# A change to a kernel

A Trainium2 kernel in raw Bass. Each change is traced through the code before it is run; then its result is given, and at the end why.

## The inputs

From the reference program:

~~~python
D_MODEL = 1024
BATCH = 1
SEQ = 256
DEPTH = 1
HEAD_DIM = 64
SB_HEADS = 8
SB_WIDTH = SB_HEADS * HEAD_DIM
RG_BLOCKS = 4
RG_BLOCK_DIM = 64
RG_WIDTH = RG_BLOCKS * RG_BLOCK_DIM
CA_HEADS = 4
CA_WIDTH = CA_HEADS * HEAD_DIM
D_MIX = SB_WIDTH + RG_WIDTH + CA_WIDTH
D_IN = 3 * SB_WIDTH + 2 * RG_WIDTH + CA_WIDTH
IN_SPLITS = (SB_WIDTH, 2 * SB_WIDTH, 3 * SB_WIDTH, 3 * SB_WIDTH + RG_WIDTH, 3 * SB_WIDTH + 2 * RG_WIDTH)
MEM_LEN = 256
CONV_WIDTH = 4
LRU_C = 8.0
SB_BLOCK = 128
N_EXPERTS = 64
TOP_K = 8
N_GROUPS = 8
TOPK_GROUPS = 4
D_EXPERT = 256
D_SHARED = 256
ROUTED_SCALE = 2.5
RMS_EPS = 1e-6
kernel_name = 'hybrid_stickbreak_rglru_memxattn_moe'
_drawn_inputs = setup_inputs
def setup_inputs(seed: int = 0) -> dict:
    key = jax.random.key(seed)
    ks = jax.random.split(key, 28)
    f = jnp.float32
    L = DEPTH
    def nrm(k, shape, fan_in):
        return jax.random.normal(k, shape, f) * fan_in ** -0.5
    def gain(k, shape):
        return 1.0 + 0.02 * jax.random.normal(k, shape, f)
    def small(k, shape):
        return 0.02 * jax.random.normal(k, shape, f)
    u = jax.random.uniform(ks[11], (L, RG_WIDTH), f, 0.9, 0.999)
    a0 = u ** (1.0 / LRU_C)
    lru_lambda = jnp.log(a0) - jnp.log1p(-a0)
    return {
        'x': jax.random.normal(ks[0], (BATCH, SEQ, D_MODEL), f),
        'mem': jax.random.normal(ks[1], (BATCH, MEM_LEN, D_MODEL), f),
        'norm_mix_g': gain(ks[2], (L, D_MODEL)),
        'norm_mem_g': gain(ks[3], (L, D_MODEL)),
        'w_in': nrm(ks[4], (L, D_MODEL, D_IN), D_MODEL),
        'conv_w': nrm(ks[5], (L, CONV_WIDTH, RG_WIDTH), CONV_WIDTH),
        'conv_b': small(ks[6], (L, RG_WIDTH)),
        'w_rgate': nrm(ks[7], (L, RG_BLOCKS, RG_BLOCK_DIM, RG_BLOCK_DIM), RG_BLOCK_DIM),
        'b_rgate': small(ks[8], (L, RG_WIDTH)),
        'w_igate': nrm(ks[9], (L, RG_BLOCKS, RG_BLOCK_DIM, RG_BLOCK_DIM), RG_BLOCK_DIM),
        'b_igate': small(ks[10], (L, RG_WIDTH)),
        'lru_lambda': lru_lambda,
        'w_mem_kv': nrm(ks[12], (L, D_MODEL, 2 * CA_WIDTH), D_MODEL),
        'q_norm_g': gain(ks[13], (L, HEAD_DIM)),
        'k_norm_g': gain(ks[14], (L, HEAD_DIM)),
        'g_out_sb': gain(ks[15], (L, SB_WIDTH)),
        'g_out_rg': gain(ks[16], (L, RG_WIDTH)),
        'g_out_ca': gain(ks[17], (L, CA_WIDTH)),
        'w_out': nrm(ks[18], (L, D_MIX, D_MODEL), D_MIX),
        'norm_ffn_g': gain(ks[19], (L, D_MODEL)),
        'w_router': nrm(ks[20], (L, D_MODEL, N_EXPERTS), D_MODEL),
        'router_bias': 0.01 * jax.random.normal(ks[21], (L, N_EXPERTS), f),
        'w_gate_e': nrm(ks[22], (L, N_EXPERTS, D_MODEL, D_EXPERT), D_MODEL),
        'w_up_e': nrm(ks[23], (L, N_EXPERTS, D_MODEL, D_EXPERT), D_MODEL),
        'w_down_e': nrm(ks[24], (L, N_EXPERTS, D_EXPERT, D_MODEL), D_EXPERT),
        'w_gate_sh': nrm(ks[25], (L, D_MODEL, D_SHARED), D_MODEL),
        'w_up_sh': nrm(ks[26], (L, D_MODEL, D_SHARED), D_MODEL),
        'w_down_sh': nrm(ks[27], (L, D_SHARED, D_MODEL), D_SHARED),
    }
def setup_inputs(seed=0):
    import zlib
    import numpy as np
    out = dict(_drawn_inputs(seed))
    spreads = {}
    factors = {'b_rgate': 3.591, 'b_igate': 2.779}
    for name, (base, spread) in spreads.items():
        noise = np.random.default_rng([zlib.crc32(name.encode()), seed]).standard_normal(out[name].shape)
        drawn = base * np.exp(spread * noise) if base else spread * noise
        out[name] = __import__('jax').numpy.asarray(drawn.astype(out[name].dtype))
    for name, factor in factors.items():
        out[name] = (out[name] * factor).astype(out[name].dtype)
    return out
~~~

## The kernel

This version passes the check below. Parts that the changes do not touch are left out, as marked.

~~~python
import concourse.bass as bass
from concourse import mybir
from contextlib import ExitStack
def hybrid_decoder_layer(
    nc: bass.Bass,
    x, mem, norm_mix_g, norm_mem_g, w_in, conv_w, conv_b, w_rgate, b_rgate, w_igate, b_igate, lru_lambda,
    w_mem_kv, q_norm_g, k_norm_g, g_out_sb, g_out_rg, g_out_ca, w_out, norm_ffn_g, w_router, router_bias,
    w_gate_e, w_up_e, w_down_e, w_gate_sh, w_up_sh, w_down_sh, out,
):
    F32, F32R, BF16, I32 = mybir.dt.float32, mybir.dt.float32r, mybir.dt.bfloat16, mybir.dt.int32
    ALU = mybir.AluOpType
    ACT = mybir.ActivationFunctionType
    AX = mybir.AxisListType
    P = 128
    _, SEQ, D = x.shape
    NT = SEQ // P
    KD = D // P
    HD = 64
    SB, RG, CA = 512, 256, 256
    SB_HEADS, CA_HEADS = SB // HD, CA // HD
    NE, GROUPS, DE = w_router.shape[2], 8, w_gate_e.shape[3]
    EG = NE // GROUPS
# ... lines 23 to 68 stand in the diff
    o_A = o_ring + 96 * KB
    o_R = o_A + 32 * KB
    o_V = o_R + 24 * KB
    o_O = o_V + 16 * KB
    def at(name, offset, shape, dt=F32):
        return nc.alloc_sbuf_tensor_at(name, shape, dt, offset=offset)
    class Space:
        def __init__(self, offset):
            self.offset = offset
        def __call__(self, name, shape, dt=F32):
            t = at(name, self.offset, shape, dt)
            n = 1
            for s in shape[1:]:
# ... lines 82 to 91 stand in the diff
    hT = at("hT", o_ring + 48 * KB, [P, KD, SEQ])
    memT = at("memT", o_ring + 56 * KB, [P, KD, SEQ])
    hT_hi = at("hT_hi", o_ring + 16 * KB, [P, KD, SEQ], F32R)
    hT_lo = at("hT_lo", o_ring + 24 * KB, [P, KD, SEQ], F32R)
# ... lines 96 to 102 left out
    ca_sq = at("ca_sq", o_ring + 68 * KB, [P, 2, NT, CA])
    mem_in = at("mem_in", o_ring + 88 * KB, [P, NT, D])
    wA = [at(f"wA{g}", o_A + 8 * KB * g, [P, KD, 256]) for g in range(4)]
    wo = at("wo", o_A, [P, KD, D])
# ... lines 107 to 113 stand in the diff
    rg_i = r("rg_i", [P, 2, SEQ])
    rg_a = r("rg_a", [P, 2, SEQ])
# ... lines 116 to 120 left out
    xn2T = at("xn2T", o_R + 16 * KB, [P, KD, SEQ])
# ... lines 122 to 142 left out
    gate = r("gate", [P, 2, SEQ])
# ... lines 144 to 147 left out
    ov_xg = at("ov_xg", o_O + 8 * KB, [P, KD, P])
# ... lines 149 to 165 left out
    posv = rt("posv", [P, NT, NV])
    gatesv = rt("gatesv", [P, NT, NV, 2], F32R)
    perm = rt("perm", [NE, NV])
    ids = rt("ids", [1, NV], I32)
# ... lines 170 to 213 left out
    before = r("before", [P, NE])
# ... lines 215 to 218 left out
    MIX, MEM, GOUT, CW, CB, BR, BI, LAM, QN, KN = 0, 8, 16, 24, 32, 34, 36, 38, 40, 41
    with ExitStack() as ctx:
        ps = ctx.enter_context(nc.psum_tensor("ps", [P, 8, 512], F32))
        U, T, Y, ACC = 0, 1, (2, 3), (4, 5, 6, 7)
        (
            x_loaded, mem_loaded, vec_loaded, wg_loaded, wV_loaded, kv_loaded, wo_loaded, x1_loaded,
            gffn_loaded, rt_loaded, rb_loaded, consts, zeroed, ssq_act, std_act, xn_dve, vec_ps, vec_dve,
            xT_ps, xT_act, xT_dve, memT_ps, memT_act, memT_dve, unit_ps, unit_act, unit_dve, conv_dve, z_ps,
# ... lines 227 to 234 stand in the diff
            ca_rs_dve, gates_dve, ahi_act, alo_dve, whi_act, wlo_dve, yg_act, ysum_pool, g_rt_act,
        ) = [ctx.enter_context(nc.semaphore(name)) for name in """
            x_loaded mem_loaded vec_loaded wg_loaded wV_loaded kv_loaded wo_loaded x1_loaded gffn_loaded
            rt_loaded rb_loaded consts zeroed ssq_act std_act xn_dve vec_ps vec_dve xT_ps xT_act xT_dve
            memT_ps memT_act memT_dve unit_ps unit_act unit_dve conv_dve z_ps bc_act mask_pool w_dve
# ... lines 240 to 246 stand in the diff
            ca_rt_act ca_rs_dve gates_dve ahi_act alo_dve whi_act wlo_dve yg_act ysum_pool g_rt_act
# ... lines 248 to 255 stand in the diff
        walk = [("unit", n) for n in range(4)] + [("mem_norm", 0)] + [
            ("unit", 4), ("split_w", 0), ("unit", 5), ("split_w", 1), ("unit", 6), ("unit", 7), ("memT", 0)]
        for i in range(1, 15):
            walk.append(("unit", 7 + i))
# ... lines 260 to 270 left out
                       for g in gs for t in ts for half in range(2)]
        ACT_K, DVE_K = [0, 1, 4, 5], [2, 3, 6, 7]
# ... lines 273 to 290 stand in the diff
                if pick_parts[c] and pick_parts[c][-1][2] == g.width and g.v != FIXED:
                    pick_parts[c][-1][3] += g.n
                else:
                    pick_parts[c].append([g.column, g.v, g.width, g.n])
# ... lines 295 to 298 left out
        def copied(eng, c, step):
            if c == 0:
                eng.wait_ge(xg_act, step + 1)
            elif step % 2 == 0:
# ... lines 303 to 315 stand in the diff
                return w_in[0][:, c:c + n].rearrange("(k p) n -> p k n", p=P)
            sp.dma_start(x_in[:], x[0].rearrange("(t p) d -> p t d", p=P)).then_inc(x_loaded, 16)
            def rows(v, n):
                return v.rearrange("(a p) -> a p", a=n)
            at_row = 0
            for v, n in ((norm_mix_g[0], 8), (norm_mem_g[0], 8), (g_out_sb[0], 4), (g_out_rg[0], 2), (g_out_ca[0], 2),
                         (conv_w[0].rearrange("t c -> (t c)"), 8), (conv_b[0], 2), (b_rgate[0], 2), (b_igate[0], 2),
                         (lru_lambda[0], 2)):
                sp.dma_start(vecs[at_row:at_row + n, :], rows(v, n)).then_inc(vec_loaded, 16)
                at_row += n
            for i, v in enumerate((q_norm_g[0], k_norm_g[0])):
                for half in range(2):
                    sp.dma_start(vecs[QN + i:QN + i + 1, half * HD:(half + 1) * HD], rows(v, 1)).then_inc(vec_loaded, 16)
            for g in range(4):
                sp.dma_start(wA[g][:], cols(256 * g, 256)).then_inc(wA_loaded[g], 16)
            sp.dma_start(mem_in[:], mem[0].rearrange("(t p) d -> p t d", p=P)).then_inc(mem_loaded, 16)
            sp.dma_start(wV[:], cols(2 * SB, SB)).then_inc(wV_loaded, 16)
            for g in (2, 0, 1):
                if g == 0:
                    sp.dma_start(w_kv[:], w_mem_kv[0].rearrange("(k p) n -> p k n", p=P)).then_inc(kv_loaded, 16)
                sp.dma_start(wR[g][:], cols(3 * SB + 256 * g, 256)).then_inc(wR_loaded[g], 16)
            def expert(w, e, k):
                return w[0, e].rearrange("(p k) n -> p k n", k=k)
            def ranked(w, e, k):
                return w[0, bass.ds(e, 1)].rearrange("o (p k) n -> p (o k) n", k=k)
            def expert(w, e, k):
# ... lines 342 to 397 stand in the diff
                sp.wait_ge(gu_ps, 2 * NG)
                with nc.sync.Fori(0, n_more) as i:
# ... lines 400 to 413 stand in the diff
                    c = slice(half * 512, (half + 1) * 512)
# ... lines 415 to 417 left out
        def _(pool):
            chain = [0]
            def link(ins):
                chain[0] += 1
                ins.then_inc(pool_chain, 1)
                pool.wait_ge(pool_chain, chain[0])
# ... lines 424 to 481 left out
            diagonal(upper_off[:], -512.0, ALU.not_equal, 0, P).then_inc(order_pool, 1)
            pool.wait_ge(ysq_act, 4)
            link(pool.tensor_tensor(y_sq[:, 0:2, :], y_sq[:, 0:2, :], y_sq[:, 2:4, :], ALU.add))
            pool.tensor_tensor(y_sq[:, 0, :], y_sq[:, 0, :], y_sq[:, 1, :], ALU.add).then_inc(ysum_pool, 1)
            pool.wait_ge(unit_ps, 26)
            pool.dma_start(g_ffn[:], norm_ffn_g[0].partition_broadcast(P)).then_inc(gffn_loaded, 16)
            for k in (4, 6):
                pool.wait_ge(ysq_act, k + 2)
                pool.tensor_tensor(y_sq[:, k, :], y_sq[:, k, :], y_sq[:, k + 1, :], ALU.add).then_inc(ysum_pool, 1)
        @block.scalar
        def _(act):
            chain = [0]
            def link(ins):
                chain[0] += 1
                ins.then_inc(act_chain, 1)
                act.wait_ge(act_chain, chain[0])
# ... lines 498 to 522 left out
            def evac(n):
# ... lines 524 to 538 left out
                else:
                    dst, bias = (rg_r, BR) if n == 20 else (rg_i, BI)
# ... lines 541 to 694 left out
        def _(dve):
            chain = [0]
            def link(ins):
                chain[0] += 1
                ins.then_inc(dve_chain, 1)
                dve.wait_ge(dve_chain, chain[0])
# ... lines 701 to 738 left out
            def evac(n):
                dve.wait_ge(unit_ps, n + 1)
                b = ps[:, n % 4, :]
                if n < 8:
                    dst, src = qk[:, n, :], b[:, 0:SEQ]
                elif n < 10:
                    dst, src = v_sb[:, n - 8, :], b
                elif n < 12:
                    dst, src = ca_raw[:, 0, n - 10, :], b[:, 0:CA]
                elif n < 14:
                    link(nc.vector.tensor_copy(v_ca[:, n - 12, :], b[:, CA:2 * CA]))
                    dst, src = ca_raw[:, 1, n - 12, :], b[:, 0:CA]
                elif n < 16:
                    dst, src = xpad[:, n - 14, 3:3 + SEQ], b[:, 0:SEQ]
                elif n < 18:
                    dst, src = gate[:, n - 16, :], b[:, 0:SEQ]
# ... lines 755 to 931 left out
            def route(t):
# ... lines 933 to 948 left out
                nc.vector.tensor_scalar(picked[:, t, :], repl[:, t, :], HUGE, None, ALU.is_equal).then_inc(route_dve, 1)
            def shared_hidden(t):
                dve.wait_ge(s_sg_act, t + 1)
                nc.vector.tensor_tensor(s_h[:, t].rearrange("q k p -> q p k"), s_sg[:, t, :].rearrange("q (p k) -> q p k", k=KH),
                                        ps[:, 6 + t, DE:2 * DE].rearrange("q (p k) -> q p k", k=KH), ALU.mult).then_inc(s_h_dve, 1)
# ... lines 954 to 958 left out
            def low_part(t):
                dve.wait_ge(split_act, t + 1)
                dve.wait_ge(x2T_ps, 2 * t + 2)
                nc.vector.tensor_tensor(xlo[:, t], xn2[:, t], xhi[:, t].bitcast(F32), ALU.subtract).then_inc(split_dve, 1)
# ... lines 963 to 967 left out
            def shared_evac(t):
                dve.wait_ge(s_hT_ps, t + 1)
                nc.vector.tensor_copy(s_hT[:, :, t * P:(t + 1) * P],
                                      ps[:, 4 + t, 0:KH * P].rearrange("p (k q) -> p k q", k=KH)).then_inc(s_hT_dve, 1)
# ... lines 972 to 974 left out
            dve.wait_ge(route_dve, 2)
# ... lines 976 to 979 left out
            def build_pick(c):
                for column, v, width, n in pick_parts[c]:
                    for t in range(NT):
                        src = posm[:, t, v:v + n] if v < FIXED else posv[:, t, v - FIXED:v - FIXED + n]
                        nc.vector.tensor_tensor(
                            pick[c % 2][:, t, column:column + n * width].rearrange("p (e s) -> p e s", s=width),
                            iota1[:, 0:width].unsqueeze(1).to_broadcast([P, n, width]),
                            src.unsqueeze(2).to_broadcast([P, n, width]), ALU.is_equal).then_inc(pick_dve, 1)
            build_pick(0)
            dve.wait_ge(order_pool, 1)
            CNT, CNT_COL = NT * NE, 3 * NE + SEQ
            nc.vector.tensor_scalar(pos_T[:], ps[0:NE, T, 3 * NE:3 * NE + SEQ], 513.0, None, ALU.add).then_inc(perm_dve, 1)
# ... lines 992 to 997 left out
            nc.vector.tensor_scalar(perm[:], rank_row[:], rank[:], None, ALU.is_equal).then_inc(perm_dve, 1)
# ... lines 999 to 1004 left out
            def split_gates(dst, src):
                link(nc.vector.tensor_copy(dst[:, :, :, 0:1], src))
                nc.vector.tensor_tensor(dst[:, :, :, 1:2], src, dst[:, :, :, 0:1].bitcast(F32),
                                        ALU.subtract).then_inc(gates_dve, 1)
            split_gates(gates2, gatew[:].unsqueeze(3))
# ... lines 1010 to 1017 stand in the diff
                link(nc.vector.tensor_scalar(room[:, 0:1], rank[:], float(HALF), float(SLOTS // 2), ALU.is_lt, ALU.mult))
                for limit, cmp, more in ((2.0, ALU.is_lt, SLOTS), (float(NE - FIXED), ALU.is_ge, SLOTS // 2)):
                    link(nc.vector.tensor_scalar(room[:, 1:2], rank[:], limit, float(more), cmp, ALU.mult))
                    link(nc.vector.tensor_tensor(room[:, 0:1], room[:, 0:1], room[:, 1:2], ALU.add))
# ... lines 1022 to 1047 left out
            def slot_gates(dst, sem, n=2):
                for side in range(n):
                    rws = slice(side * P // n, (side + 1) * P // n)
                    nc.vector.reduce_sum(dst[rws], ps[rws, T, SEQ + 2 * side:SEQ + 2 * side + 2], AX.X).then_inc(sem, 1)
            def hidden(dst, sem):
                nc.vector.tensor_tensor(dst[:].rearrange("q k p -> q p k"), e_sg[:].rearrange("q (p k) -> q p k", k=KH),
                                        ps[:, U, DE:2 * DE].rearrange("q (p k) -> q p k", k=KH), ALU.mult).then_inc(sem, 1)
            def hidden_T(sem):
                nc.vector.tensor_copy(e_hT[:], ps[:, U, 0:2 * P].rearrange("p (k t) -> p k t", k=KH)).then_inc(sem, 1)
            def extra_pair(i):
                for side in range(2):
                    e = nc.vector.value_load(extra[0:1, bass.ds(2 * i + side, 1)], min_val=0, max_val=NE - 1)
                    first = nc.vector.value_load(extra[0:1, bass.ds(2 * i + (P + side), 1)], min_val=SLOTS // 2, max_val=SEQ)
# ... lines 1061 to 1065 left out
                nc.vector.tensor_copy(ov_xg[:, 4:8, :], ps[:, Y[1], :].rearrange("p (a b) -> p a b", a=4)).then_inc(ov_xg_dve, 1)
# ... lines 1067 to 1078 left out
            def group(g):
                if g is chunks[g.chunk][0] and g.chunk and len(g.steps):
                    dve.wait_ge(pt_ps, g.index)
# ... lines 1082 to 1085 left out
                dve.wait_ge(sg_act, g.index + 1)
# ... lines 1087 to 1089 left out
                for step in g.steps[1:]:
                    dve.wait_ge(gather_ps, STEPS * (g.chunk + 1) + step + 1)
                    nc.vector.tensor_copy(xg[(g.chunk + 1) % 2][:, 2 * step:2 * step + 2, :].rearrange("p k s -> p (k s)"),
                                          ps[:, Y[1], :]).then_inc(xg_dve, 1)
                dve.wait_ge(hT_ps, g.index + 1)
                hidden_T(hTs_dve)
                dve.wait_ge(S_act, g.index + 1)
# ... lines 1097 to 1101 left out
                if g.index == 1:
                    dve.wait_ge(gatev_ps, 1)
                    split_gates(gatesv, ps[:, U, 0:NT * NV].rearrange("p (t v) -> p t v", t=NT).unsqueeze(3))
                    nc.vector.tensor_copy(caps[:], ps[:, U, 2 * P:2 * P + NE]).then_inc(caps_dve, 1)
                dve.wait_ge(gslot_dve, gates_summed(g))
# ... lines 1107 to 1127 left out
        def _(pe):
            mm = nc.tensor.matmul
# ... lines 1130 to 1213 left out
            for kind, n in walk:
# ... lines 1215 to 1219 left out
                elif kind == "z":
# ... lines 1221 to 1230 left out
                    mm(ps[:, 4 + n % 2, P:NZ], q[:, P:SEQ], k, start=True, stop=True).then_inc(z_ps, 1)
# ... lines 1232 to 1260 left out
            def project(u, part=None):
# ... lines 1262 to 1266 left out
                chunks = ((0, 1, 2, 3), (4, 5), (6, 7))[g]
# ... lines 1268 to 1303 left out
            def router(t):
                pe.wait_ge(x2T_act, 1 + 2 * t)
                pe.wait_ge(x2T_dve, 1)
                for k in range(KD):
                    last = mm(ps[:, 4 + t, 0:NE], xn2T[:, k, t * P:(t + 1) * P], w_rt[:, k, :],
                              start=k == 0, stop=k == KD - 1)
# ... lines 1310 to 1316 stand in the diff
            def shared_transpose(t):
                pe.wait_ge(s_h_dve, t + 1)
                for kk in range(KH):
                    last = nc.tensor.transpose(ps[:, 4 + t, kk * P:(kk + 1) * P], s_h[:, t, kk, :], ident[:])
                last.then_inc(s_hT_ps, 1)
            def shared_down(t, half):
# ... lines 1323 to 1336 stand in the diff
            shared_gate_up(0, range(3, 4))
# ... lines 1338 to 1340 left out
            pe.wait_ge(route_dve, 2)
            pe.wait_ge(order_pool, 1)
# ... lines 1343 to 1356 left out
            def gather_step(c, step):
# ... lines 1358 to 1361 left out
                last.then_inc(gather_ps, 1)
            def permute():
                pe.wait_ge(perm_dve, 2)
# ... lines 1365 to 1367 left out
                mm(ps[0:1, U, 2 * P:2 * P + NV], row[0:NE, :], perm[:], start=True, stop=True).then_inc(perm_ps, 1)
            pe.wait_ge(split_dve, 2)
            pe.wait_ge(pick_dve, picks_built(0))
            for step in range(STEPS):
                if step >= 2:
                    copied(pe, 0, step - 2)
# ... lines 1374 to 1392 stand in the diff
                last.then_inc(sem, 1)
            def slots_T(picks, gate_cols, n, sem):
                for t in range(NT):
                    nc.tensor.transpose(ps[:, T, t * P:(t + 1) * P], picks(t).bitcast(F32), ident[:])
# ... lines 1397 to 1409 stand in the diff
                    for half in range(2):
                        for i, y in enumerate((hi, lo)):
                            last = mm(ps[:, ACC[2 * t + half], :], to_token[:, t * P:(t + 1) * P],
                                      y[:, half * 512:(half + 1) * 512], start=first and i == 0, stop=final and i == 1,
                                      skip_group_check=True)
# ... lines 1415 to 1421 stand in the diff
                        last = mm(ps[:, Y[k // 4], k % 4 * P:(k % 4 + 1) * P], part[:, t, k, :], ov_pick[:, t, :],
# ... lines 1423 to 1427 left out
                for side in range(2):
                    e = nc.tensor.value_load(extra[0:1, bass.ds(2 * i + side, 1)], min_val=0, max_val=NE - 1)
                    for t in range(NT):
                        last = mm(ps[:, T, SEQ + 2 * side:SEQ + 2 * side + 2], ov_pick[:, t, :],
                                  gates2[:, t, bass.ds(e, 1), :], start=t == 0, stop=t == NT - 1)
# ... lines 1433 to 1445 stand in the diff
                scatter(S[0], yhi, ylo, last_ps, final=True)
            def group(g):
                buf, c0 = pick[g.chunk % 2], g.column
                source = xg[g.chunk % 2]
                if g.index == TABLE:
                    pe.wait_ge(item_dve, 1)
                    pe.wait_ge(S_act, g.index)
                    pe.wait_ge(gslot_dve, gates_summed(groups[g.index - 1]))
# ... lines 1454 to 1456 left out
                if g.index:
                    pe.wait_ge(hTs_dve, g.index)
                if g.index == 0:
                    pe.wait_ge(ids_dve, 1)
                if g.index == 1:
                    pe.wait_ge(gateT_act, 1)
# ... lines 1463 to 1470 stand in the diff
                    pe.wait_ge(yhi_act, 2 * g.index)
                    pe.wait_ge(ylo_dve, 2 * g.index)
                if len(g.steps) and g is chunks[g.chunk][0]:
                    pe.wait_ge(pick_dve, picks_built(g.chunk + 1))
# ... lines 1475 to 1479 left out
                pe.wait_ge(h_dve, g.index + 1)
                hidden_T(e_h, hT_ps)
                if g.index == 0:
                    pe.wait_ge(gates_dve, 1)
# ... lines 1484 to 1488 left out
                if g.index == 0:
                    for t in range(NT):
                        shared_transpose(t)
                    pe.wait_ge(hTs_dve, 1)
                    for t in range(NT):
                        last = nc.tensor.transpose(ps[0:NE, U, t * P:(t + 1) * P], gatew[:, t, :], ident[:])
                    last.then_inc(gateT_ps, 1)
                else:
                    if g.index == 1:
                        pe.wait_ge(s_hT_dve, NT)
                    pe.wait_ge(S_act, g.index)
                    scatter(S[(g.index - 1) % 2], yhi, ylo, first=g.index == 1)
                if g.index == 1:
                    pe.wait_ge(hTs_dve, 2)
                    pe.wait_ge(room_dve, 1)
                    for t in range(NT):
# ... lines 1505 to 1520 stand in the diff
                group(g)
            pe.wait_ge(yhi_act, 2 * NG)
            pe.wait_ge(ylo_dve, 2 * NG)
            pe.wait_ge(S_act, NG)
# ... lines 1525 to 1532 left out
def kernel(**inputs):
# ... lines 1534 to 1539 left out
    for name in _INS:
        a = _np.ascontiguousarray(inputs[name])
        arrays[f"in_{name}"] = a
        args.append(nc.dram_tensor(f"in_{name}", a.shape, _mybir.dt.from_np(a.dtype), kind="ExternalInput").ap())
# ... lines 1544 to 1547 left out
~~~

## The check

Each version is built for the chip and then run in the instruction-level simulator with its race detector on. The run must end, and the outputs must be finite and agree with the reference within bounds. A version can fail by a data race, a semaphore race, a deadlock, NaN or inf, wrong values, a read of memory that it has not written, or a refusal by the build. The simulator fills memory that was never written with NaN and refuses most reads of bytes that still belong to an earlier tile. The race detector takes semaphore waits and drains, with what follows from them, as order. Queue order serves between TensorE's matmuls and transposes, except in the row-tile case below; on another engine it does not order a compute instruction's write after an earlier compute instruction's read, whatever the distance. It also counts as data races, when nothing orders them, two engines on one PSUM bank and 32-partition quadrant, reads included; two matmuls from different row tiles of one tiling mode into one bank and quadrant; and two Pool instructions in which different Q7 cores both read or both write the same 16 partitions, the cores being counted from each operand's start partition. A wait on an engine's compute instruction covers its earlier compute instructions. Most reads of SBUF or PSUM bytes last written under another tensor's name are refused, padding included.

## Change 1, to the kernel above

~~~diff
--- before.py
+++ after.py
@@ -23,46 +23,51 @@
     KH = DE // P
     SLOTS = 64
     FIXED, HALF, TABLE = 6, 30, 8
-    STEPS, SHARED = KD // 2, 3
+    STEPS, SHARED = KD // 2, 11
     EPS = 1e-6
     HUGE = 3.0e38
     SCALE = HD ** -0.5
-    RING = 5
+    CELLS = 16
     WARM_UP = 8
     class Group:
-        def __init__(self, width, v, experts, new, last):
-            self.width, self.v, self.experts, self.new, self.last = width, v, experts, new, last
-            self.n = P // width
-    pairs, quads = list(range(2, HALF, 2)), list(range(HALF, NE - FIXED, 4))
-    plan = [("pair", None)] * (FIXED // 2) + [("quad", quads.pop(0)), ("quad", quads.pop(0)), ("wide", 0)]
-    while pairs or quads:
-        plan += [("pair", pairs.pop(0)) for _ in range(min(3, len(pairs)))]
-        plan += [("quad", quads.pop(0))]
-    groups, rank_of, v_wide, n_entry = [], [], None, 1
-    for kind, r in plan:
-        n = 4 if kind == "quad" else 2
-        entries = list(range(n_entry, n_entry + n))
-        n_entry += n
-        v = FIXED + len(rank_of) if r is not None else entries[0] - 1
-        groups.append(Group(P // n, v, entries, True, kind != "wide"))
-        if r is not None:
-            rank_of += [r + i for i in range(n)]
-        if kind == "wide":
-            v_wide = v + 2
-            groups.append(Group(P // n, v_wide, entries, False, True))
-            rank_of += [r + i for i in range(n)]
+        def __init__(self, width, v, experts):
+            self.width, self.v, self.experts, self.n = width, v, experts, P // width
+    singles, pairs, quads = [0, 1], list(range(2, HALF, 2)), list(range(HALF, NE - FIXED, 4))
+    kinds = ["pair"] * (FIXED // 2) + ["quad"] * 2 + (["pair"] * 3 + ["quad", "single"]) * 2 + (["pair"] * 3 + ["quad"]) * 2
+    kinds += ["pair"] * 2 + ["quad"]
+    groups, rank_of = [], []
+    for i, kind in enumerate(kinds):
+        n = {"single": 1, "pair": 2, "quad": 4}[kind]
+        entries = [sum(g.n for g in groups) + 1 + j for j in range(n)]
+        groups.append(Group(P // n, entries[0] - 1, entries))
+        if i >= FIXED // 2:
+            r = {"single": singles, "pair": pairs, "quad": quads}[kind].pop(0)
+            rank_of += [r + j for j in range(n)]
+    assert not singles + pairs + quads
     NG, NV = len(groups), len(rank_of)
     chunks = [groups[i:i + 2] for i in range(0, NG, 2)]
     for c, members in enumerate(chunks):
         for i, g in enumerate(members):
             g.index, g.chunk, g.column = groups.index(g), c, i * P
             g.steps = range(2 * i, 2 * i + 2) if c + 1 < len(chunks) else range(0)
-    gu_end = {0: None}
-    d_end = {}
+    loads, freed_cells = [("gate", 0), ("up", 0)], []
     for g in groups:
-        if g.last:
-            for e in g.experts:
-                gu_end[e] = d_end[e] = g.index
+        loads += [(part, e) for part in ("gate", "up", "down") for e in g.experts]
+        freed_cells += [(part, e, g.index) for part in ("gate", "up") for e in g.experts]
+        if g.index == 0:
+            freed_cells += [("gate", 0, 0), ("up", 0, 0)]
+        freed_cells += [("down", e, g.index) for e in g.experts]
+        if g.index == SHARED:
+            loads.append(("down", 0))
+            freed_cells.append(("down", 0, g.index))
+    cell_of = dict(zip(loads, [0, 1, 3, 6, 4, 7, 5, 8, 9, 2, 10, 12, 11, 13, 14, 15]))
+    fill_of = {load: 1 for load in cell_of}
+    taken_from = {}
+    for load, (part, e, at_group) in zip(loads[CELLS:], freed_cells):
+        cell_of[load] = cell_of[part, e]
+        fill_of[load] = fill_of[part, e] + 1
+        taken_from[load] = (part, e, at_group)
+    fills_in_all = [max(fill_of[load] for load in loads if cell_of[load] == i) for i in range(CELLS)]
     KB = 1024
     base = (nc.sbuf_base + 31) // 32 * 32
     o_ring = base
@@ -82,10 +87,10 @@
                 n *= s
             self.offset += (n * (2 if dt == BF16 else 4) + 31) // 32 * 32
             return t
-    gu_at = [o_ring + 24 * KB * s for s in range(4)] + [o_A + 16 * KB]
-    d_at = [o_ring + 24 * KB * s + 16 * KB for s in range(4)] + [o_R + 8 * KB]
-    ring_gu = [at(f"ring_gu{s}", gu_at[s], [P, 2, KD, DE]) for s in range(RING)]
-    ring_d = [at(f"ring_d{s}", d_at[s], [P, KH, D]) for s in range(RING)]
+    cell_at = [o_ring + 8 * KB * i for i in range(12)] + [o_A + 16 * KB, o_A + 24 * KB, o_R + 8 * KB, o_O + 8 * KB]
+    cell_gu = [at(f"cell_gu{i}", cell_at[i], [P, KD, DE]) for i in range(CELLS)]
+    cell_d = [at(f"cell_d{i}", cell_at[i], [P, KH, D]) for i in range(CELLS)]
+    s_gu = at("s_gu", cell_at[0], [P, 2, KD, DE])
     xn = at("xn", o_ring, [P, NT, D])
     memn = at("memn", o_ring + 8 * KB, [P, NT, D])
     x_in = at("x_in", o_ring + 24 * KB, [P, NT, D])
@@ -107,7 +112,6 @@
     xg = [at(f"xg{b}", o_A + 8 * KB * b, [P, KD, 2 * P]) for b in range(2)]
     s_sg = at("s_sg", o_V + 4 * KB, [P, NT, DE])
     s_h = at("s_h", o_V + 6 * KB, [P, NT, KH, P])
-    s_d = [at("s_d0", o_O + 8 * KB, [P, D]), at("s_d1", o_V + 4 * KB, [P, D])]
     wR = [at(f"wR{g}", o_R + 8 * KB * g, [P, KD, 256]) for g in range(3)]
     r = Space(o_R)
     rg_r = r("rg_r", [P, 2, SEQ])
@@ -227,8 +231,8 @@
             bc_act, mask_pool, w_dve, wT_ps, wT_act, o_ps, yT_dve, lam_act, lam_dve, gelu_dve, gelu_act,
             rg_act, camax_dve, cap_dve, oca_ps, oca_dve, yrg_dve, ysq_act, wo_ps, x1_dve, x2T_ps, x2T_act,
             x2T_dve, split_act, rt_ps, score_act, route_dve, count_ps, cnt_dve, s_gu_ps,
-            s_sg_act, s_h_dve, s_hT_ps, s_hT_dve, pick_dve, order_pool, perm_dve, perm_ps, ids_dve, gateT_ps, gateT_act, gatev_ps, s_d_loaded, split_dve, gather_ps, xg_act, xg_dve, gu_ps,
-            sg_act, h_dve, hT_ps, hTs_dve, pt_ps, S_act, gslot_dve, y_ps, yhi_act, ylo_dve,
+            s_sg_act, s_h_dve, s_hT_ps, s_hT_dve, pick_dve, order_pool, perm_dve, perm_ps, ids_dve, gateT_ps, gateT_act, gatev_ps, split_dve, gather_ps, xg_act, xg_dve, gu_ps,
+            sg_act, h_dve, hT_ps, hTs_dve, pt_ps, S_act, gslot_dve, y_ps, s_down_ps, yhi_act, ylo_dve,
             ov_pick_dve, ov_gather_ps, ov_xg_act, ov_xg_dve, ov_pt_ps, ov_S_act, ov_gslot_dve, ov_gu_ps,
             ov_sg_act, ov_h_dve, ov_hT_ps, ov_hTs_dve, ov_y_ps, ov_yhi_act, ov_ylo_dve, item_dve, room_dve, caps_dve,
             item_ps, extra_dve, last_ps, out_dve, stored, act_chain, dve_chain, pool_chain, rg_dve, ca_ss_dve, ca_rt_act,
@@ -240,7 +244,7 @@
             wT_ps wT_act o_ps yT_dve lam_act lam_dve gelu_dve gelu_act rg_act camax_dve cap_dve oca_ps
             oca_dve yrg_dve ysq_act wo_ps x1_dve x2T_ps x2T_act x2T_dve split_act rt_ps
             score_act route_dve count_ps cnt_dve s_gu_ps s_sg_act s_h_dve s_hT_ps s_hT_dve
-            pick_dve order_pool perm_dve perm_ps ids_dve gateT_ps gateT_act gatev_ps s_d_loaded split_dve gather_ps xg_act xg_dve gu_ps sg_act h_dve hT_ps hTs_dve pt_ps S_act gslot_dve y_ps
+            pick_dve order_pool perm_dve perm_ps ids_dve gateT_ps gateT_act gatev_ps split_dve gather_ps xg_act xg_dve gu_ps sg_act h_dve hT_ps hTs_dve pt_ps S_act gslot_dve y_ps s_down_ps
             yhi_act ylo_dve ov_pick_dve ov_gather_ps ov_xg_act ov_xg_dve ov_pt_ps ov_S_act
             ov_gslot_dve ov_gu_ps ov_sg_act ov_h_dve ov_hT_ps ov_hTs_dve ov_y_ps ov_yhi_act ov_ylo_dve
             item_dve room_dve caps_dve item_ps extra_dve last_ps out_dve stored act_chain dve_chain pool_chain rg_dve ca_ss_dve
@@ -248,8 +252,7 @@
         """.split()]
         wA_loaded = [ctx.enter_context(nc.semaphore(f"wA_loaded{g}")) for g in range(4)]
         wR_loaded = [ctx.enter_context(nc.semaphore(f"wR_loaded{g}")) for g in range(3)]
-        gu_loaded = [[ctx.enter_context(nc.semaphore(f"gu_loaded{i}_{h}")) for h in range(2)] for i in range(RING)]
-        d_loaded = [ctx.enter_context(nc.semaphore(f"d_loaded{i}")) for i in range(RING)]
+        cell_loaded = [ctx.enter_context(nc.semaphore(f"cell_loaded{i}")) for i in range(CELLS)]
         block = ctx.enter_context(nc.Block())
         owner = ["act" if n % 2 == 0 else "dve" for n in range(18)]
         owner += ["dve", "dve", "act", "act"] + ["act"] * 4 + ["dve"] * 5 + [None, None] + ["dve"] * 2
@@ -273,18 +276,8 @@
         def freed(eng, n):
             count = owner[:n + 1].count(owner[n])
             eng.wait_ge(unit_act if owner[n] == "act" else unit_dve, count)
-        gu_order = [1, 2, 0] + [e for g in groups[1:] if g.last for e in g.experts]
-        d_order = [e for g in groups if g.last for e in g.experts]
-        gu_slot, gu_fill, gu_taken = {e: e for e in range(RING)}, {e: 1 for e in range(RING)}, {}
-        for i, e in enumerate(range(RING, n_entry)):
-            gu_taken[e] = gu_order[i]
-            gu_slot[e], gu_fill[e] = gu_slot[gu_order[i]], gu_fill[gu_order[i]] + 1
-        d_slot, d_fill, d_taken = {e: e % RING for e in range(1, RING + 1)}, {e: 1 for e in range(1, RING + 1)}, {}
-        for i, e in enumerate(range(RING + 1, n_entry)):
-            d_taken[e] = d_order[i]
-            d_slot[e], d_fill[e] = d_slot[d_order[i]], d_fill[d_order[i]] + 1
-        gu_total = [max(gu_fill[e] for e in gu_slot if gu_slot[e] == n) for n in range(RING)]
-        d_total = [max(d_fill[e] for e in d_slot if d_slot[e] == n) for n in range(RING)]
+        def wait_loaded(eng, part, e):
+            eng.wait_ge(cell_loaded[cell_of[part, e]], 16 * fill_of[part, e])
         pick_parts = [[] for _ in chunks]
         for c, members in enumerate(chunks):
             for g in members:
@@ -303,13 +296,17 @@
                 eng.wait_ge(xg_act, STEPS + 2 * (c - 1) + step // 2 + 1)
             else:
                 eng.wait_ge(xg_dve, 2 * (c - 1) + step // 2 + 1)
-        K_HALF = [slice(0, KD // 2), slice(KD // 2, KD)]
-        def load_gate_up(sp, e, h, gate_src, up_src):
-            n = gu_slot[e]
-            sp.dma_start(ring_gu[n][:, 0, K_HALF[h]], gate_src[:, K_HALF[h]]).then_inc(gu_loaded[n][h], 16)
-            sp.dma_start(ring_gu[n][:, 1, K_HALF[h]], up_src[:, K_HALF[h]]).then_inc(gu_loaded[n][h], 16)
-        def load_down(sp, e, down_src):
-            sp.dma_start(ring_d[d_slot[e]][:], down_src).then_inc(d_loaded[d_slot[e]], 16)
+        def load_cell(sp, part, e, src):
+            i = cell_of[part, e]
+            sp.dma_start((cell_d if part == "down" else cell_gu)[i][:], src).then_inc(cell_loaded[i], 16)
+        def wait_cell(sp, part, e):
+            held, owner_of, at_group = taken_from[part, e]
+            if owner_of == 0 and held != "down":
+                sp.wait_ge(s_gu_ps, NT)
+            elif owner_of == 0:
+                sp.wait_ge(s_down_ps, 1)
+            else:
+                sp.wait_ge(y_ps if held == "down" else gu_ps, 2 * at_group + (1 if held == "gate" else 2))
         @block.sync
         def _(sp):
             def cols(c, n):
@@ -342,56 +339,46 @@
                 return w[0, e].rearrange("(p k) n -> p k n", k=k)
             def ranked(w, e, k):
                 return w[0, bass.ds(e, 1)].rearrange("o (p k) n -> p (o k) n", k=k)
-            def fixed_gate_up(e, h):
-                load_gate_up(sp, e, h, expert(w_gate_e, e - 1, KD), expert(w_up_e, e - 1, KD))
-            def fixed_down(e):
-                load_down(sp, e, expert(w_down_e, e - 1, KH))
+            experts_of = {"gate": w_gate_e, "up": w_up_e, "down": w_down_e}
+            shared_of = {"gate": w_gate_sh, "up": w_up_sh, "down": w_down_sh}
+            rows_of = {"gate": KD, "up": KD, "down": KH}
+            def load_fixed(part, e):
+                load_cell(sp, part, e, expert(experts_of[part], e - 1, rows_of[part]))
+            def load_shared(part):
+                load_cell(sp, part, 0, shared_of[part][0].rearrange("(p k) n -> p k n", k=rows_of[part]))
             sp.wait_ge(unit_ps, 10)
-            for h in range(2):
-                fixed_gate_up(1, h)
-            fixed_down(1)
+            for part in ("gate", "up", "down"):
+                load_fixed(part, 1)
             sp.wait_ge(unit_ps, 14)
             sp.dma_start(wo[:], w_out[0].rearrange("(k p) n -> p k n", p=P)).then_inc(wo_loaded, 16)
             sp.wait_ge(o_ps, SB_HEADS)
-            for h in range(2):
-                load_gate_up(sp, 0, h, w_gate_sh[0].rearrange("(p k) n -> p k n", k=KD), w_up_sh[0].rearrange("(p k) n -> p k n", k=KD))
-            fixed_down(5)
+            load_shared("gate")
+            load_shared("up")
+            load_fixed("gate", 4)
             sp.wait_ge(unit_ps, 20)
             for e in (2, 3):
-                for h in range(2):
-                    fixed_gate_up(e, h)
-                fixed_down(e)
+                for part in ("gate", "up", "down"):
+                    load_fixed(part, e)
             sp.wait_ge(wo_ps, len(projections))
-            for h in range(2):
-                fixed_gate_up(4, h)
+            load_fixed("up", 4)
+            load_fixed("down", 4)
             sp.wait_ge(ssq_act, 6)
-            fixed_down(4)
-            shared_down_src = w_down_sh[0].rearrange("(p k) n -> p k n", k=KH)
-            sp.wait_ge(route_dve, 2)
-            sp.dma_start(s_d[0][:], shared_down_src[:, 0]).then_inc(s_d_loaded, 16)
-            for h in range(2):
-                for e in (5, 6):
-                    sp.wait_ge(gu_ps, 2 * gu_end[gu_taken[e]] + h + 1)
-                    fixed_gate_up(e, h)
-            sp.wait_ge(s_hT_ps, NT)
-            sp.dma_start(s_d[1][:], shared_down_src[:, 1]).then_inc(s_d_loaded, 16)
-            sp.wait_ge(y_ps, 2 * d_end[d_taken[6]] + 2)
-            fixed_down(6)
-            sp.wait_ge(ids_dve, 1)
-            for g in groups[FIXED // 2:]:
-                if g.new:
-                    chosen = [nc.sync.value_load(ids[0:1, g.v - FIXED + i:g.v - FIXED + i + 1], min_val=0, max_val=NE - 1)
-                              for i in range(g.n)]
-                    for h in range(2):
-                        for e, r in zip(g.experts, chosen):
-                            if gu_taken[e] == 0:
-                                sp.wait_ge(s_gu_ps, NT)
-                            else:
-                                sp.wait_ge(gu_ps, 2 * gu_end[gu_taken[e]] + h + 1)
-                            load_gate_up(sp, e, h, ranked(w_gate_e, r, KD), ranked(w_up_e, r, KD))
-                    for e, r in zip(g.experts, chosen):
-                        sp.wait_ge(y_ps, 2 * d_end[d_taken[e]] + 2)
-                        load_down(sp, e, ranked(w_down_e, r, KH))
+            load_fixed("gate", 5)
+            sp.wait_ge(gates_dve, 1)
+            load_fixed("gate", 6)
+            for part, e in loads[CELLS:]:
+                if e > FIXED and part == "gate" and e == min(g.experts[0] for g in groups if e in g.experts):
+                    sp.wait_ge(ids_dve, 1)
+                    n = next(g.n for g in groups if e in g.experts)
+                    first, chosen = e, [nc.sync.value_load(ids[0:1, e + i - FIXED - 1:e + i - FIXED], min_val=0, max_val=NE - 1)
+                                        for i in range(n)]
+                wait_cell(sp, part, e)
+                if e == 0:
+                    load_shared(part)
+                elif e <= FIXED:
+                    load_fixed(part, e)
+                else:
+                    load_cell(sp, part, e, ranked(experts_of[part], chosen[e - first], rows_of[part]))
             sp.wait_ge(extra_dve, 1)
             n_more = nc.sync.value_load(n_extra[0:1, 0:1], min_val=0, max_val=NE // 2)
             with nc.sync.If(n_more > 0):
@@ -400,14 +387,13 @@
                     sp.wait_ge(ov_gu_ps, 2 * i + 1)
                     e0 = nc.sync.value_load(extra[0:1, bass.ds(2 * i, 1)], min_val=0, max_val=NE - 1)
                     e1 = nc.sync.value_load(extra[0:1, bass.ds(2 * i + 1, 1)], min_val=0, max_val=NE - 1)
-                    for h in range(2):
-                        for n, e in ((0, e0), (1, e1)):
-                            sp.dma_start(ring_gu[n][:, 0, K_HALF[h]], ranked(w_gate_e, e, KD)[:, K_HALF[h]]).then_inc(gu_loaded[n][h], 16)
-                            sp.dma_start(ring_gu[n][:, 1, K_HALF[h]], ranked(w_up_e, e, KD)[:, K_HALF[h]]).then_inc(gu_loaded[n][h], 16)
+                    for part, add in (("gate", 0), ("up", 1)):
+                        for i0, e in ((0, e0), (3, e1)):
+                            sp.dma_start(cell_gu[i0 + add][:], ranked(experts_of[part], e, KD)).then_inc(cell_loaded[i0 + add], 16)
                     sp.wait_ge(y_ps, 2 * NG)
                     sp.wait_ge(ov_y_ps, 2 * i + 1)
-                    for n, e in ((0, e0), (1, e1)):
-                        sp.dma_start(ring_d[n][:], ranked(w_down_e, e, KH)).then_inc(d_loaded[n], 16)
+                    for i0, e in ((0, e0), (3, e1)):
+                        sp.dma_start(cell_d[i0 + 2][:], ranked(w_down_e, e, KH)).then_inc(cell_loaded[i0 + 2], 16)
             for t in range(NT):
                 for half in range(2):
                     sp.wait_ge(out_dve, 2 * t + half + 1)
@@ -1010,8 +996,6 @@
             dve.wait_ge(perm_ps, 1)
             link(nc.vector.tensor_copy(posv[:], ps[:, U, 0:NT * NV].rearrange("p (t v) -> p t v", t=NT)))
             nc.vector.tensor_copy(ids[:], ps[0:1, U, 2 * P:2 * P + NV]).then_inc(ids_dve, 1)
-            w0 = v_wide - FIXED
-            link(nc.vector.tensor_scalar(posv[:, :, w0:w0 + 2], posv[:, :, w0:w0 + 2], -float(SLOTS), None, ALU.add))
             build_pick(1)
             shared_hidden(0)
             def room_left():
@@ -1310,7 +1294,7 @@
                 last.then_inc(rt_ps, 1)
             def shared_gate_up(t, chunks=range(KD)):
                 for k in chunks:
-                    last = mm(ps[:, 6 + t, :], xn2T[:, k, t * P:(t + 1) * P], ring_gu[0][:, :, k, :],
+                    last = mm(ps[:, 6 + t, :], xn2T[:, k, t * P:(t + 1) * P], s_gu[:, :, k, :],
                               start=k == 0, stop=k == KD - 1)
                 if k == KD - 1:
                     last.then_inc(s_gu_ps, 1)
@@ -1323,14 +1307,14 @@
                 pe.wait_ge(s_hT_dve, t + 1)
                 for kk in range(KH):
                     last = mm(ps[:, ACC[2 * t + half], :], s_hT[:, kk, t * P:(t + 1) * P],
-                              s_d[kk][:, half * 512:(half + 1) * 512], start=False, stop=False,
+                              cell_d[cell_of["down", 0]][:, kk, half * 512:(half + 1) * 512], start=False, stop=False,
                               skip_group_check=True)
                 return last
             transpose_xn2(0)
             project(11)
             router(0)
-            for h in range(2):
-                pe.wait_ge(gu_loaded[0][h], 32)
+            wait_loaded(pe, "gate", 0)
+            wait_loaded(pe, "up", 0)
             pe.wait_ge(x1_dve, 12)
             shared_gate_up(0, range(3))
             transpose_xn2(1)
@@ -1374,19 +1358,15 @@
                 gather_step(0, step)
                 if step == 2:
                     permute()
-            def gate_up(rows, entries, sem, chunk=None):
-                w = P // len(entries)
+            def gate_or_up(rows, part, cells, sem, chunk=None):
+                w, cols = P // len(cells), slice(0, DE) if part == "gate" else slice(DE, 2 * DE)
                 for k in range(KD):
-                    if k % 4 == 0:
-                        for n, count in entries:
-                            pe.wait_ge(gu_loaded[n][k // 4], count)
                     if chunk is not None and k % 2 == 0:
                         copied(pe, chunk, k // 2)
-                    for side, (n, count) in enumerate(entries):
-                        last = mm(ps[side * w:(side + 1) * w, U, :], rows(k, slice(side * w, (side + 1) * w)),
-                                  ring_gu[n][:, :, k, :], start=k == 0, stop=k == KD - 1)
-                    if k % 4 == 3:
-                        last.then_inc(sem, 1)
+                    for side, i in enumerate(cells):
+                        last = mm(ps[side * w:(side + 1) * w, U, cols], rows(k, slice(side * w, (side + 1) * w)),
+                                  cell_gu[i][:, k, :], start=k == 0, stop=k == KD - 1)
+                last.then_inc(sem, 1)
             def hidden_T(h, sem):
                 for kk in range(KH):
                     last = nc.tensor.transpose(ps[:, U, kk * P:(kk + 1) * P], h[:, kk, :], ident[:])
@@ -1397,13 +1377,13 @@
                 for t in range(NT):
                     last = mm(ps[:, T, SEQ:SEQ + 2 * n], picks(t), gate_cols(t), start=t == 0, stop=t == NT - 1)
                 last.then_inc(sem, 1)
-            def down(slots, sem):
-                w = P // len(slots)
+            def down(cells, sem):
+                w = P // len(cells)
                 for half in range(2):
                     for kk in range(KH):
-                        for side, n in enumerate(slots):
+                        for side, n in enumerate(cells):
                             last = mm(ps[side * w:(side + 1) * w, Y[half], :], e_hT[:, kk, side * w:(side + 1) * w],
-                                      ring_d[n][:, kk, half * 512:(half + 1) * 512], start=kk == 0, stop=kk == KH - 1)
+                                      cell_d[n][:, kk, half * 512:(half + 1) * 512], start=kk == 0, stop=kk == KH - 1)
                     last.then_inc(sem, 1)
             def scatter(to_token, hi, lo, sem=None, first=False, final=False):
                 for t in range(NT):
@@ -1415,7 +1395,6 @@
                         if final:
                             last.then_inc(sem, 1)
             def extra_pair(i):
-                na, nb = 0, 1
                 pe.wait_ge(ov_pick_dve, 4 * i + 4)
                 for k in range(KD):
                     for j, (part, t) in enumerate(((xhi, 0), (xhi, 1), (xlo, 0), (xlo, 1))):
@@ -1433,13 +1412,16 @@
                 last.then_inc(ov_pt_ps, 1)
                 pe.wait_ge(ov_xg_act, i + 1)
                 pe.wait_ge(ov_xg_dve, i + 1)
-                gate_up(lambda k, c: ov_xg[:, k, c], [(n, 32 * (i + (gu_total[n] + 1))) for n in (na, nb)], ov_gu_ps)
+                for part, cells in (("gate", (0, 3)), ("up", (1, 4))):
+                    for n in cells:
+                        pe.wait_ge(cell_loaded[n], 16 * (i + (fills_in_all[n] + 1)))
+                    gate_or_up(lambda k, c: ov_xg[:, k, c], part, cells, ov_gu_ps)
                 pe.wait_ge(ov_h_dve, i + 1)
                 hidden_T(e_h, ov_hT_ps)
-                pe.wait_ge(d_loaded[na], 16 * (i + (d_total[na] + 1)))
-                pe.wait_ge(d_loaded[nb], 16 * (i + (d_total[nb] + 1)))
+                for n in (2, 5):
+                    pe.wait_ge(cell_loaded[n], 16 * (i + (fills_in_all[n] + 1)))
                 pe.wait_ge(ov_hTs_dve, i + 1)
-                down((na, nb), ov_y_ps)
+                down((2, 5), ov_y_ps)
                 pe.wait_ge(ov_yhi_act, 2 * i + 2)
                 pe.wait_ge(ov_ylo_dve, 2 * i + 2)
                 pe.wait_ge(ov_S_act, i + 1)
@@ -1463,8 +1445,11 @@
                 if g.index == 2:
                     pe.wait_ge(gates_dve, 2)
                     pe.wait_ge(caps_dve, 1)
-                gate_up(lambda k, c: source[:, k, c0 + c.start:c0 + c.stop], [(gu_slot[e], 32 * gu_fill[e]) for e in g.experts], gu_ps,
-                        chunk=g.chunk if g is chunks[g.chunk][0] else None)
+                for part in ("gate", "up"):
+                    for e in g.experts:
+                        wait_loaded(pe, part, e)
+                    gate_or_up(lambda k, c: source[:, k, c0 + c.start:c0 + c.stop], part, [cell_of[part, e] for e in g.experts],
+                               gu_ps, g.chunk if part == "gate" and g is chunks[g.chunk][0] else None)
                 if g.index == 0:
                     shared_gate_up(1, range(3, KD))
                 else:
@@ -1505,16 +1490,17 @@
                         mm(ps[:, U, t * NV:(t + 1) * NV], gate_T[:, t * P:(t + 1) * P], perm[:], start=True, stop=True)
                     mm(ps[:, U, 2 * P:2 * P + NE], ones[0:NE, :], above[:], start=True, stop=True).then_inc(gatev_ps, 1)
                 for e in g.experts:
-                    pe.wait_ge(d_loaded[d_slot[e]], 16 * d_fill[e])
+                    wait_loaded(pe, "down", e)
                 pe.wait_ge(hTs_dve, g.index + 1)
                 for step in g.steps:
                     copied(pe, g.chunk + 1, step)
-                down([d_slot[e] for e in g.experts], y_ps)
+                down([cell_of["down", e] for e in g.experts], y_ps)
                 if g.index == SHARED:
-                    pe.wait_ge(s_d_loaded, 32)
+                    wait_loaded(pe, "down", 0)
                     for t in range(NT):
                         for half in range(2):
-                            shared_down(t, half)
+                            last = shared_down(t, half)
+                    last.then_inc(s_down_ps, 1)
             pe.sem_inc(ov_gu_ps, 1)
             pe.sem_inc(ov_y_ps, 1)
             for g in groups:
~~~

### Trace

Step 1. Hunks in order.
- Constants: `SHARED` 3 → 11, `RING` → `CELLS = 16`. `Group` is rewritten, singles replace the wide groups, and a static cell plan appears (`loads`, `freed_cells`, `cell_of`, `fill_of`, `taken_from`).
- Allocation: `ring_gu`/`ring_d` become `cell_gu[i]`/`cell_d[i]` over 16 places of 8 KB. New name `s_gu` at `cell_at[0]`. `s_d` is removed.
- Semaphores: `s_d_loaded`, `gu_loaded` and `d_loaded` go; `s_down_ps` and `cell_loaded[16]` come.
- Helpers: `wait_loaded`, `load_cell`, `wait_cell`.
- Sync queue: fixed loads per cell, one loop over `loads[CELLS:]`, and the extra pairs on cells 0 to 5.
- Vector: the `-SLOTS` shift of `posv` for the wide group is removed.
- Tensor: `shared_gate_up` reads `s_gu`; `shared_down` reads a cell; `gate_or_up` splits bank `U` into columns 0:256 and 256:512; `down`, `extra_pair` and the group body follow.

Step 2. Is the plan consistent? `kinds` has 3 + 2 + 10 + 8 + 3 = 26 groups. Pairs after the first three number 6 + 6 + 2 = 14, and `range(2, 30, 2)` has 14. Quads are 2 + 2 + 2 + 1 = 7, and `range(30, 58, 4)` has 7. There are two singles. `assert not singles + pairs + quads` holds, and NV = 2 + 28 + 28 = 58. Experts total 64, so `loads` has 2 + 192 + 1 = 195 entries and the dynamic part has 179.

Step 3. First 16 loads. The order is gate0, up0, gate1, gate2, up1, up2, down1, down2, gate3, gate4, up3, up4, down3, down4, gate5, gate6. The listed cells are 0, 1, 3, 6, 4, 7, 5, 8, 9, 2, 10, 12, 11, 13, 14, 15.
- Expert 1 takes cells 3, 4, 5, ring bytes 24 to 48 KB, after `unit_ps` 10: the same bytes and wait as old slot 1.
- gate0, up0 and gate4 fill 0 to 24 KB after `o_ps`, as old slot 0 and `fixed_down(5)` did.
- Experts 2 and 3 fill 48 to 96 KB after `unit_ps` 20, unchanged.
- up4 and down4 go to `o_A` + 16 and + 24 KB after `wo_ps`; gate5 goes to `o_R` + 8 KB after `ssq_act` 6. Both places had these guards.
- gate6 in cell 15 covers `o_O` + 8 to 16 KB, where `s_d[0]` covered only 4 KB. Its guard is now `gates_dve` 1. What stands in the last 4 KB is in left-out lines.

Step 4. Can the sync queue block on itself? `loads[16]` is up5 and takes gate1, so it waits `gu_ps >= 1`, which group 0's gate pass gives. up6, down5 and down6 take gate2, up1 and up2. Group 3's gate7 takes gate0 and waits `s_gu_ps` = NT, reached in group 0 by `shared_gate_up(1, range(3, KD))`. Middle trip: group 8 (a quad) has loads at positions 62 to 73, taking `freed_cells` 46 to 57. Those end inside group 7's entries 56 to 61. down0 is at position 2 + 3·29 = 89 and takes entry 73, the last down of group 8, ahead of group 11. Later loads keep the same lag of 16 entries. No cycle shows in the plan.

Step 5. Are the counts right? `gate_or_up` increments `sem` once per part, so `gu_ps` rises by two per group. The guard `2 * at_group + 1` for gate and `+ 2` for up matches. `y_ps` also rises by two. Each refill of a cell is issued only after its reader has finished, and that reader waited for `16 * fill_of`. So two DMAs are not in flight on one `cell_loaded`, as the Trainium skill's DMA page requires.

Step 6. Bank `U`: gate accumulates over all eight k into columns 0:256, then up starts in 256:512. On the Trainium skill's PSUM page, `first_mm` clears a bank's bits and not its data. Gate is complete by then, so nothing is lost.

Step 7. Who writes each new name? `load_cell` writes `(cell_d if part == "down" else cell_gu)[i][:]`. `gate_or_up` reads `cell_gu[i]`, `down` reads `cell_d[n]`, and `shared_down` reads `cell_d[cell_of["down", 0]]`. In each case the name matches the load's part, even where one cell alternates between the two views.

`s_gu` is different. It is allocated by `s_gu = at("s_gu", cell_at[0], [P, 2, KD, DE])`, 2·8·256·4 = 16 KB, which is the bytes of cells 0 and 1. `load_shared("gate")` and `load_shared("up")` go through `load_cell` with cells 0 and 1, so the DMAs write `cell_gu0` and `cell_gu1`. No printed line of the change uses `s_gu` as a destination, and being a new name, it is not in the unchanged lines.

The read is `s_gu[:, :, k, :]`, the moving operand in `shared_gate_up`. The waits `wait_loaded(pe, "gate", 0)` and `wait_loaded(pe, "up", 0)` order it after the data lands, and the numbers would be right: gate at offset 0, up at offset 8 KB. Yet the check refuses such a read, of bytes last written under another tensor's name. With k = 0, partition bytes 0 to 1023 belong to `cell_gu0` and 8192 to 9215 to `cell_gu1`. Neither belongs to `s_gu`. The first such read is `shared_gate_up(0, range(3))`, before any routed group.

Step 8. Could something stop it sooner? Up to that call the printed waits concern loads that Step 3 matched to old places. Left for later: a single has width 128, so `iota1[:, 0:width]` must have 128 columns; its allocation is left out. `ov_xg` is written over cell 15's bytes only in the extra pairs. The build-time width question cannot be settled from the printed lines.

Step 9. Ranking. The read of `s_gu` is certain on every schedule and comes early in the run, regardless of order. The unknowns, the tail of cell 15 and the width of `iota1`, are only possible faults. The forecast is a refused read of bytes still belonging to `cell_gu0` and `cell_gu1`.

Verdict before the run: it reads memory that it has not written, or goes out of bounds (chance of passing: 5 in 100).

### Result

The version read memory that it had not written, or went out of bounds.

~~~text
RuntimeError: Attempt to read data for sbuf tensor s_gu_81 (id: 38) accessed memory that's potentially conflicting with
  - cell_gu0_49 (line 79, 
~~~

## Trying a fix

Step 7 found this fault: the message's `s_gu_81` is the operand `s_gu`, and `cell_gu0_49` names the bytes `load_cell` wrote; the text is cut after `line 79,`. Shared gate and up loads must write `s_gu`. Likewise, the extras reuse cells 3 and 4 before their last down readers (loads 192, 194) finish; they need `y_ps`.

~~~diff
--- before.py
+++ after.py
@@ -299,5 +299,9 @@
         def load_cell(sp, part, e, src):
             i = cell_of[part, e]
-            sp.dma_start((cell_d if part == "down" else cell_gu)[i][:], src).then_inc(cell_loaded[i], 16)
+            if e == 0 and part != "down":
+                dst = s_gu[:, 0 if part == "gate" else 1]
+            else:
+                dst = (cell_d if part == "down" else cell_gu)[i][:]
+            sp.dma_start(dst, src).then_inc(cell_loaded[i], 16)
         def wait_cell(sp, part, e):
             held, owner_of, at_group = taken_from[part, e]
@@ -383,5 +387,5 @@
             n_more = nc.sync.value_load(n_extra[0:1, 0:1], min_val=0, max_val=NE // 2)
             with nc.sync.If(n_more > 0):
-                sp.wait_ge(gu_ps, 2 * NG)
+                sp.wait_ge(y_ps, 2 * NG)
                 with nc.sync.Fori(0, n_more) as i:
                     sp.wait_ge(ov_gu_ps, 2 * i + 1)
~~~

Both halves of `s_gu` are now written under its own name at the same bytes, with the same semaphore counts, and `s_gu_ps` still guards the refill. The extra loads wait for the last down pass, which needs nothing further from the sync queue, so no cycle arises. No space is added. The width of `iota1`, the tail of cell 15 and the longer life of `s_hT` rest on left-out lines and may hide a second fault. Chance of passing: 73 in 100.

The patched version passed the check.

The run confirms that the refused read is gone; the patched version was not run on a chip. For that read, hunk 1 only quiets the check: addresses, waits and counts stay the same. Hunk 2 adds real order, but no run tested it alone, and the result does not say whether `n_more > 0` occurred. It gives up the overlap of the first extra gate and up loads with the last down pass, for cells 0 and 1 too, which need no such wait. The later `sp.wait_ge(y_ps, 2 * NG)` inside the loop is now redundant. The tries name the width of `iota1`, the tail of cell 15 and the life of `s_hT` as risks in left-out lines; none stopped the run.

## Why change 1 failed

The rule comes from the check's statement: most reads of SBUF or PSUM bytes last written under another tensor's name are refused. In the passing kernel the load and the read both used `ring_gu[0]`.

The second rule is that a refill must wait for the last reader of its bytes. Separate places protected it before: gate and up loads never shared bytes with down loads.

A chip would not be harmed by the refused read: gate lies at offset 0 and up at 8 KB, and the waits for the full 16 order the read after the landing, as the Trainium skill's DMA page requires.

The trace in hindsight. Step 7 decided it, with the right names and bytes; the message as shown confirms `cell_gu0`, and `cell_gu1` is not visible in it.

Step 5 is false: "Each refill of a cell is issued only after its reader has finished". The extra pairs' first pass refills cells 3 and 4 after `sp.wait_ge(gu_ps, 2 * NG)`, with no wait for `y_ps`; its wait for `ov_gu_ps` is met by `pe.sem_inc(ov_gu_ps, 1)`, which stands before the groups. Loads 192 and 194, both downs of the last group, sit in those cells, so `down` may still be reading them. The step's next sentence fails with it: nothing there waits for these loads to land, so two DMAs can be in flight on `cell_loaded[3]` or `cell_loaded[4]`. Hunk 2 puts a wait for `y_ps` ahead of these refills. The race needs `n_more > 0`, and the failing run stopped before it. It also needs `extra_dve`, on which the sync queue waits just before, to be raised before the last down pass ends; the instruction that raises it stands in left-out lines.

The other counts recompute. Step 8's `iota1` width and Step 3's tail of cell 15 rested on left-out lines; the patched version, with both unchanged, passed in the simulator.

To carry over. When a buffer plan gives one place several tensor names, match for each read the name under which its bytes were last written, besides the addresses and waits. When loads with different readers share cells, as gate, up and down loads do here, check that every refill, the extra-pair ones included, waits for the reader of the cell's last resident.
